# A change to a kernel

A Trainium2 kernel in Tile for eight cores. Each change is traced through the code before it is run; then its result is given, and at the end why.

## The inputs

From the reference program:

~~~python
D_MODEL = 1024
BATCH = 1
SEQ = 512
DEPTH = 1
CHUNK = 64
EPS = 1e-6
A_HEADS = 8
A_HEAD_DIM = 64
A_WIDTH = A_HEADS * A_HEAD_DIM
KV_RANK = 128
IDX_HEADS = 4
IDX_DIM = 64
TOPK_MAX = 256
Q_BLOCK = 128
S5_WIDTH = 512
S5_GROUP = 16
S5_GROUPS = S5_WIDTH // S5_GROUP
S5_STATE = 64
DT_MIN = 0.001
DT_MAX = 0.1
C_HEADS = 4
C_HEAD_DIM = 128
C_WIDTH = C_HEADS * C_HEAD_DIM
C_CONV = 4
D_FF = 2816
FFN_CONV = 3
N_BRANCH = 3
IN_SPLITS = (A_WIDTH, KV_RANK, IDX_HEADS * IDX_DIM, IDX_DIM, IDX_HEADS,
             S5_WIDTH,
             3 * C_WIDTH, C_WIDTH, C_HEADS, C_HEADS,
             N_BRANCH * D_MODEL)
N_IN = (A_WIDTH + KV_RANK + IDX_HEADS * IDX_DIM + IDX_DIM + IDX_HEADS + S5_WIDTH
        + 3 * C_WIDTH + C_WIDTH + 2 * C_HEADS + N_BRANCH * D_MODEL)
kernel_name = 'hybrid_dsa_s5_gdn_encoder'
_first_inputs = setup_float32
_narrow_inputs = setup_float32
~~~

The reference program's inputs, by name, type and shape, before any split over the cores:

~~~text
x: bfloat16 [1, 512, 1024]
attn_norm_g: bfloat16 [1, 1024]
w_in: bfloat16 [1, 1024, 6604]
kv_norm_g: bfloat16 [1, 128]
w_uk: bfloat16 [1, 128, 8, 64]
w_uv: bfloat16 [1, 128, 8, 64]
w_proj_a: bfloat16 [1, 512, 1024]
s5_a_re: bfloat16 [1, 32, 64]
s5_a_im: bfloat16 [1, 32, 64]
s5_log_dt: bfloat16 [1, 32]
s5_b_re: bfloat16 [1, 32, 64, 16]
s5_b_im: bfloat16 [1, 32, 64, 16]
s5_c_re: bfloat16 [1, 32, 16, 64]
s5_c_im: bfloat16 [1, 32, 16, 64]
s5_d: bfloat16 [1, 512]
w_glu: bfloat16 [1, 512, 512]
w_proj_b: bfloat16 [1, 512, 1024]
gdn_conv_w: bfloat16 [1, 4, 1536]
gdn_a_log: bfloat16 [1, 4]
gdn_dt_bias: bfloat16 [1, 4]
gdn_norm_g: bfloat16 [1, 128]
w_proj_c: bfloat16 [1, 512, 1024]
w_out: bfloat16 [1, 1024, 1024]
ffn_norm_g: bfloat16 [1, 1024]
w_up: bfloat16 [1, 1024, 5632]
ffn_conv_w: bfloat16 [1, 3, 5632]
w_down: bfloat16 [1, 2816, 1024]
final_norm_g: bfloat16 [1024]
~~~

## The kernel

This version passes the check below. Parts that the changes do not touch are left out, as marked.

~~~python
import numpy as np
import ml_dtypes
import concourse.bass as bass
import concourse.tile as tile
from concourse import mybir
AF = mybir.ActivationFunctionType
OP = mybir.AluOpType
AX = mybir.AxisListType
BF = mybir.dt.bfloat16
F32 = mybir.dt.float32
I32 = mybir.dt.int32
GROUPS = [list(range(8))]
ALL = ("core_a", "core_b", "hbm")
EPS = 1e-6
NEG = -1.0e30
SEL = -3.0e38
_DBG = None
TAGS = {'x': 'x', 'wout0': 'x', 'dsend': 'x', 'xT': 'xT', 'wout1': 'xT', 'drecv': 'xT', 'xg': 'xg', 'h2a': 'xg', 'wgt': 'wgt', 'wdn': 'wgt', 'whl': 'whl', 'wup': 'whl', 'wik2': 'wik2', 'Pn': 'wik2', 'PTt': 'widx', 'oall': 'wpab', 'wpab': 'wpab', 'hid': 'dgw', 'dgf': 'csel_s', 'gtall': 'xo', 'N_0': 'GB', 'NT_0': 'dm', 'N_1': 'E2', 'PT_2': 'N1T', 'Fm': 'N1', 'FTn': 'PT_0', 'F2T': 'NT_1', 'R': 'wk_', 'W': 'wq_', 'Y': 'wzv', 'x1': 'ci0', 'x1g': 'ci1', 'acc0': 'ct', 'acc1': 'ct2', 'gt': 'tk0', 'eq': 'tk1', 'ysend': 'KT', 'gsnd': 'dgw', 'Z': 'dgw', 'gsend': 'ci0', 'gall': 'kq', 'junk': 'wik2', 'x1r': 'ik', 'acc2': 'attn', 'tg': 'W1', 'yg': 'W2', 'oc': 'W1T', 'sq1': 'W2T', 'h2': 'toep', 'ssg': 'sc0', 'xf': 'rstdB', 'osnd': 'PT_1', 'wt': 'kq', 'warm': 'zs', 'sq1_': 'Bc_', 'Bc': 'Bc_', 'tB': 'tB', 'wt2': 'rr', 'X1': 'th', 'X2': 'fx', 'Gh': 'ct', 'r8': 'ct2', 'osq': 'decay', 'Xn': 'ci1', 'olat': 'E', 'oa': 'N_2', 'Qt': 'N_2', 'junk2': 'junk2', 'ckr': 'ct', 'hx': 'wpab', 'junk3': 'dgw', 'sp': 'wik2', 'spf': 'spf', 'gb': 'dg', 'dg': 'dg'}
def input_shard_spec():
    return {
        "s5_a_re": (None, ALL, None),
        "s5_a_im": (None, ALL, None),
        "s5_log_dt": (None, ALL),
        "s5_b_re": (None, ALL, None, None),
        "s5_b_im": (None, ALL, None, None),
        "s5_c_re": (None, ALL, None, None),
        "s5_c_im": (None, ALL, None, None),
        "s5_d": (None, ALL),
        "w_down": (None, ALL, None),
    }
def dbg(tc, name, ap):
    if _DBG is not None:
        _DBG(tc, name, ap)
def _const_bf():
    i = np.arange(128)
    same64 = (i[:, None] // 64) == (i[None, :] // 64)
    same16 = (i[:, None] // 16) == (i[None, :] // 16)
    ident = np.eye(128)
    U = ((i[:, None] <= i[None, :]) & same64).astype(np.float32)
    maskneg = np.where(same64 & (i[:, None] >= i[None, :]), 0.0, -30000.0)
# ... lines 41 to 65 left out
def _const_core():
    c = np.zeros((8, 128, 260), np.float32)
    for r in range(8):
        m = np.where(np.arange(512) < 64 * (r + 1), 0.0, NEG)
        for h in range(2):
            c[r, 64 * h:64 * h + 64, 0:256] = m[256 * h:256 * h + 256]
            c[r, 64 * h:64 * h + 64, 256 + r // 2] = 1.0
    return c.reshape(1024, 260)
def kernel(tc, ins, outs):
    nc = tc.nc
    out = outs[0]
    V, A, P, T, S = nc.vector, nc.scalar, nc.gpsimd, nc.tensor, nc.sync
# ... lines 78 to 81 left out
    with tc.block(schedule_with_timeline_sim=True):
        with tc.sbuf_pool(name="sb", bufs=1) as sb, tc.sbuf_pool(name="wk", bufs=2) as wk, \
                tc.psum_pool(name="ps", bufs=1) as pp:
            def psb(dtype=F32, shape=(128, 512), tag="o"):
                return pp.tile(list(shape), dtype, name="ps_" + tag, tag=tag, bufs={"g": 3, "o": 4, "l": 1}[tag])
            def psg(dtype=F32, shape=(128, 512)):
                return psb(dtype, shape, "g")
            def st(shape, dtype, name):
                return sb.tile(list(shape), dtype, name=name, tag=TAGS.get(name, name))
            def a2a(dst, src, stream, pat="R p S f -> S p R f"):
                kw = {"repeat": pat} if pat.startswith("R p f") else {"rearrange": pat}
                with tc.collective(replica_groups=GROUPS, shared_outs=[dst], sems=1, stream=stream) as cc:
                    (recv,) = cc.sems
                    inc = cc.remote_dma_broadcast_einops(dst, src, remote_sem=recv, **kw)
                    cc.wait_inc(recv, inc, acquire=[dst])
# ... lines 97 to 134 left out
            def wload(name, off, w, mul=None):
                t = st([128, 8, w], BF, name)
                sl = slice(off, off + w) if mul is None else bass.ds(mul + off, w)
                S.dma_start(out=t[:], in_=w_in[:, sl].rearrange("(k p) c -> p k c", p=128))
                return t
# ... lines 140 to 216 left out
            def rows_to_bcast(col, tag):
                p = psb(tag=tag)
                dg = st([128, 4, 128], F32, "dg")
                P.tensor_tensor(dg[:], identf[:].unsqueeze(1).to_broadcast([128, 4, 128]), col.unsqueeze(2).to_broadcast([128, 4, 128]), op=OP.mult)
                T.matmul(p[:], lhsT=ones_f[:], rhs=dg[:].rearrange("p a b -> p (a b)"), start=True, stop=True)
                return p
            def proj(w, p):
                for k in range(8):
                    T.matmul(p[:], lhsT=w[:, k, :], rhs=xg[:, k, :], start=(k == 0), stop=(k == 7))
                return p
# ... lines 227 to 268 left out
            NL, NR, NC = 9, 17, 81
# ... lines 270 to 315 left out
            rkq = st([128, 8], F32, "rkq")
            def conv_branch(i, w, row):
                V.tensor_tensor(dgw[:, 4 * row:4 * row + 4, :], ident.unsqueeze(1).to_broadcast([128, 4, 128]),
                                smt[:, 17 + 4 * row:21 + 4 * row].unsqueeze(2).to_broadcast([128, 4, 128]), op=OP.mult)
                ci = st([128, 515], BF, "ci%d" % i)
                P.memset(ci[:, 0:3], 0.0)
                p = proj(w, psg())
                (A.copy if i == 0 else V.tensor_copy)(ci[:, 3:515], p[:])
                wi = 64 if i == 2 else 128
                p = psg()
                for j in range(4):
                    lt = dgw[:, 4 * row + j, :] if i < 2 else dgw[:, 4 * row + j, 64:128]
                    T.matmul(p[0:wi, :], lhsT=lt, rhs=ci[:, j:j + 512], start=(j == 0), stop=(j == 3))
                co = st([wi, 512], BF, "co%d" % i)
                A.activation(co[:], p[0:wi, :], AF.Silu, bias=zk[0:wi])
                if i == 2:
                    A.activation(zs[:], ci[0:64, 3:515], AF.Silu, bias=zk[0:64])
                return co
            def norms(i, src_):
                pn_ = psg(F32, (128, 4))
                sq = wk.tile([128, 512], BF, name="sq", tag="t1")
                V.tensor_tensor(sq[:], src_[:], src_[:], op=OP.mult)
                for n in range(4):
                    T.matmul(pn_[:, n:n + 1], lhsT=sq[:, n * 128:(n + 1) * 128], rhs=ones_b[:, 0:1], start=True, stop=True)
                V.tensor_scalar(rkq[:, 4 * i:4 * i + 4], pn_[:], EPS, None, op0=OP.add)
                P.tensor_tensor(rkq[:, 4 * i:4 * i + 4], rkq[:, 4 * i:4 * i + 4], mh4[:, 0:4], op=OP.pow)
                return rkq[:, 4 * i:4 * i + 4]
# ... lines 343 to 374 left out
            for h in range(4):
                for i in range(16):
                    T.matmul(piq[0:64, h * 64:(h + 1) * 64], lhsT=widx[:, i % 8, 128 + h * 64:192 + h * 64],
                             rhs=sp[:, 1, i // 8, i % 8, :], start=(i == 0), stop=(i == 15))
            iq = st([64, 4, 64], F32, "iq")
            A.copy(iq[:].rearrange("p h t -> p (h t)"), piq[0:64, 0:256])
            piw = psb(F32, (128, 4))
            for q in range(2):
                for i in range(16):
                    T.matmul(piw[q * 64:q * 64 + 64, 0:4], lhsT=sp[:, 1, i // 8, i % 8, :],
                             rhs=widx[:, i % 8, 448:452], start=(i == 0), stop=(i == 15))
            iw = st([128, 4], F32, "iw")
            V.tensor_copy(iw[:], piw[:, 0:4])
            sc = [st([128, 256], F32, "sc0"), st([128, 256], F32, "sc1")]
            cur = core[:, 0:256]
            for h in range(4):
                p = psb(F32, (128, 256))
                for q in range(2):
                    T.matmul(p[q * 64:q * 64 + 64, :], lhsT=iq[:, h, :], rhs=ik[:, q * 256:(q + 1) * 256], start=True, stop=True)
                r = wk.tile([128, 256], F32, name="relu", tag="t1")
                A.activation(r[:], p[:], AF.Relu)
                V.scalar_tensor_tensor(sc[h % 2][:], r[:], iw[:, h:h + 1], cur, op0=OP.mult, op1=OP.add)
                cur = sc[h % 2][:]
            dbg(tc, "score", cur)
            vs = conv_branch(2, wzv, 2)
            qs = conv_branch(1, wq_, 0)
            rq = norms(1, qs)
            TWO_PI = 2.0 * np.pi
            C1 = 6.28125
            C2 = float(TWO_PI - C1)
            MAGIC = 12582912.0
            PIC = float(np.pi) * 0.9999999
            thf = th[:].rearrange("p a b -> p (a b)")
            kq = st([128, 4 * NC], F32, "kq")
            rr = st([128, 4 * NC], F32, "rr")
            fx = st([128, 4 * NC], F32, "fx")
            V.tensor_scalar(kq[:], thf, 1.0 / TWO_PI, MAGIC, op0=OP.mult, op1=OP.add)
            V.tensor_scalar(kq[:], kq[:], -MAGIC, None, op0=OP.add)
            V.scalar_tensor_tensor(rr[:], kq[:], -C1, thf, op0=OP.mult, op1=OP.add)
            V.scalar_tensor_tensor(rr[:], kq[:], -C2, rr[:], op0=OP.mult, op1=OP.add)
            V.tensor_scalar(fx[:], rr[:], float(np.pi / 2), -TWO_PI, op0=OP.is_gt, op1=OP.mult)
            V.scalar_tensor_tensor(fx[:], rr[:], float(np.pi / 2), fx[:], op0=OP.add, op1=OP.add)
            V.tensor_scalar(rr[:], rr[:], PIC, -PIC, op0=OP.min, op1=OP.max)
            V.tensor_scalar(fx[:], fx[:], PIC, -PIC, op0=OP.min, op1=OP.max)
            sn = st([128, 4, NC], F32, "sn")
            cs = st([128, 4, NC], F32, "cs")
            A.activation(sn[:].rearrange("p a b -> p (a b)"), rr[:], AF.Sin, bias=zk[:])
            A.activation(cs[:].rearrange("p a b -> p (a b)"), fx[:], AF.Sin, bias=zk[:])
            fs = st([128, 5, 4], F32, "fs")
            bk, bk2, bkg, rqs, qg = [fs[:, i, :] for i in range(5)]
            V.tensor_tensor(bk, beta[:], rk, op=OP.mult)
            V.tensor_tensor(bk2, bk, rk, op=OP.mult)
            V.tensor_tensor(bkg, bk2, eg[:], op=OP.mult)
            V.tensor_scalar(rqs, rq, float(128.0 ** -0.5), None, op0=OP.mult)
            V.tensor_tensor(qg, rqs, eg[:], op=OP.mult)
            pG = psg()
            pQ = psg()
            for n in range(4):
                sl = slice(n * 128, (n + 1) * 128)
                T.matmul(pG[:, sl], lhsT=ks[:, sl], rhs=ks[:, sl], start=True, stop=True)
            GB = st([128, 4, 128], BF, "GB")
            for n in range(4):
                A.activation(GB[:, n, :], pG[:, n * 128:(n + 1) * 128], AF.Copy, scale=bk2[:, n:n + 1])
            N1 = st([128, 4, 128], BF, "N1")
            E = st([128, 4, 128], BF, "E")
            V.tensor_tensor(N1[:], GB[:], dm[:], op=OP.mult)
            V.tensor_tensor(E[:], GB[:], de[:], op=OP.mult)
            def act_scale(o, i, s, _, op0):
                A.activation(o, i, AF.Copy, scale=s)
            def mm4(pairs, add=None):
                p = psg()
                for n in range(4):
                    sl = slice(n * 128, (n + 1) * 128)
                    T.matmul(p[:, sl], lhsT=pairs[0][:, n, :], rhs=pairs[1][:, n, :], start=True, stop=(add is None))
                    if add is not None:
                        T.matmul(p[:, sl], lhsT=ident, rhs=add[:, n, :], start=False, stop=True)
                return p
            def ev(p, name, eng):
                d = st([128, 4, 128], BF, name)
                if eng is A:
                    A.copy(d[:].rearrange("p a b -> p (a b)"), p[:])
                else:
                    V.tensor_copy(d[:].rearrange("p a b -> p (a b)"), p[:])
                return d
            def tp4(src_, name, eng):
                p = psg(BF, (128, 512))
                for n in range(4):
                    T.transpose(p[:, n * 128:(n + 1) * 128], src_(n), ident)
                return ev(p, name, eng)
            N1T = tp4(lambda n: N1[:, n, :], "N1T", V)
            PT = st([128, 4, 128], BF, "PT1")
            V.tensor_tensor(PT[:], N1T[:], ident.unsqueeze(1).to_broadcast([128, 4, 128]), op=OP.add)
            N, NT = N1, N1T
            for lev in range(3):
                pn = mm4((NT, N))
                N2 = ev(pn, "N_%d" % lev, A if lev == 2 else V)
                if lev < 2:
                    pnt = mm4((N, NT))
                    NT2 = ev(pnt, "NT_%d" % lev, A)
                pp_ = mm4((N2, PT), add=PT)
                PT = ev(pp_, "PT_%d" % lev, A)
                N, NT = N2, NT2
            pt4 = psb(BF, (128, 64))
            T.transpose(pt4[:, 0:32], smB[:], ident[0:32, 0:32])
            smb = st([128, 32], F32, "smb")
            V.tensor_copy(smb[:], pt4[:, 0:32])
            g_ffn, g_kv = smb[:, 8:16], smb[:, 16:17]
            R = st([128, 4, 192], BF, "R")
            kd = st([128, 4, 128], BF, "kd")
            pk = psb(BF, (128, 512))
            for n in range(4):
                T.transpose(pk[:, n * 128:(n + 1) * 128], ks[:, n * 128:(n + 1) * 128], ident)
            pv = psb(BF, (128, 512))
            for n in range(4):
                T.transpose(pv[:, n * 64:(n + 1) * 64], vs[:, n * 128:(n + 1) * 128], ident[0:64, 0:64])
            for n in range(4):
                A.activation(R[:, n, 0:64], pv[:, n * 64:(n + 1) * 64], AF.Copy, scale=bk[:, n:n + 1])
                (V.tensor_scalar if n % 2 else act_scale)(R[:, n, 64:192], pk[:, n * 128:(n + 1) * 128], bkg[:, n:n + 1], None, op0=OP.mult)
                A.activation(kd[:, n, :], pk[:, n * 128:(n + 1) * 128], AF.Copy, scale=kdl[:, n:n + 1])
            for n in range(4):
                sl = slice(n * 128, (n + 1) * 128)
                T.matmul(pQ[:, sl], lhsT=qs[:, sl], rhs=ks[:, sl], start=True, stop=True)
            attn = st([128, 4, 128], BF, "attn")
            for n in range(4):
                V.scalar_tensor_tensor(attn[:, n, :], pQ[:, n * 128:(n + 1) * 128], rqs[:, n:n + 1], decay[:, n, :], op0=OP.mult, op1=OP.mult)
            attnT = tp4(lambda n: attn[:, n, :], "attnT", A)
            p = rows_to_bcast(qg, "g")
            qdT = st([128, 512], BF, "qdT")
            V.tensor_tensor(qdT[:], qs[:], p[:], op=OP.mult)
            pF = mm4((PT, E))
            Fm = ev(pF, "Fm", A)
            pFT = mm4((E, PT))
            FTn = st([128, 4, 128], BF, "FTn")
            V.tensor_scalar(FTn[:].rearrange("p a b -> p (a b)"), pFT[:], -1.0, None, op0=OP.mult)
            pF2 = mm4((Fm, FTn))
            F2T = st([128, 4, 128], BF, "F2T")
            A.activation(F2T[:].rearrange("p a b -> p (a b)"), pF2[:], AF.Copy, scale=-1.0)
            def mm192(lt, rhs, name, add=False):
                d = st([128, 4, 192], BF, name)
                for hh in range(2):
                    p = psg(F32, (128, 384))
                    for n in (0, 1):
                        nn = hh * 2 + n
# ... lines 518 to 526 left out
            Y = mm192(PT, R, "Y")
            Z = mm192(F2T, Y, "Z", add=True)
            W = mm192(FTn, Z, "W", add=True)
# ... lines 530 to 550 left out
            for n in range(8):
                j, h = n // 2, n % 2
                hs = slice(64 * h, 64 * h + 64)
                if n < 7:
                    pS = psg(F32, (128, 64))
                    T.matmul(pS[:], lhsT=kd[hs, j, :], rhs=W[hs, j, 0:64], start=True, stop=(n == 0))
                    if n > 0:
                        T.matmul(pS[:], lhsT=Xn[:, h * 4 + j, :], rhs=Sb[:], start=False, stop=True)
                    Sf2 = wk.tile([128, 64], F32, name="Sf")
                    Sb2 = wk.tile([128, 64], BF, name="Sb")
# ... lines 561 to 566 left out
                if n > 0:
                    T.matmul(pO[0:64, n * 64:(n + 1) * 64], lhsT=Sb[:], rhs=Qt[:, n * 64:(n + 1) * 64], start=True, stop=False)
                T.matmul(pO[0:64, n * 64:(n + 1) * 64], lhsT=W[:, j, 0:64], rhs=attnT[:, j, 64 * h:64 * h + 64], start=(n == 0), stop=True)
                if n < 7:
                    Sf, Sb = Sf2, Sb2
            gsend = st([64, 8, 2, 64], BF, "gsend")
            osq = st([64, 512], BF, "osq")
            A.activation(osq[:], pO[0:64, :], AF.Square)
            V.scalar_tensor_tensor(gsend[:, :, 0, :], pO[0:64, :].rearrange("p (a b) -> p a b", a=8), smb[0:64, 17:18], zs[:].rearrange("p (a b) -> p a b", a=8), op0=OP.mult, op1=OP.mult)
            p = psg()
            T.matmul(p[0:64, :], lhsT=ones_b[0:64, 0:64], rhs=osq[:], start=True, stop=True)
            A.copy(gsend[:, :, 1, :], p[0:64, :].rearrange("p (a b) -> p a b", a=8))
            dbg(tc, "gsend", gsend[:])
            pck = psb()
            for n in range(4):
                for k in range(8):
                    T.matmul(pck[:, n * 128:(n + 1) * 128], lhsT=xg[:, k, n * 128:(n + 1) * 128], rhs=widx[:, k, 0:128], start=(k == 0), stop=(k == 7))
            ckr = st([128, 4, 128], F32, "ckr")
            V.tensor_copy(ckr[:].rearrange("p a b -> p (a b)"), pck[:])
            ssc = st([128, 4], F32, "ssc")
            junk2 = st([128, 512], BF, "junk2")
            for n in range(4):
                A.activation(junk2[:, 0:128], ckr[:, n, :], AF.Square, accum_out=ssc[:, n:n + 1])
            rsc = st([128, 4], F32, "rsc")
            P.tensor_scalar(rsc[:], ssc[:], 1.0 / 128, EPS, op0=OP.mult, op1=OP.add)
            P.tensor_tensor(rsc[:], rsc[:], mh4[:, 0:4], op=OP.pow)
            ckv = st([128, 4, 128], BF, "ckv")
            P.tensor_tensor(ckv[:], ckr[:], rsc[:].unsqueeze(2).to_broadcast([128, 4, 128]), op=OP.mult)
            p = psb(BF, (128, 512))
            for n in range(4):
                T.transpose(p[:, n * 128:(n + 1) * 128], ckv[:, n, :], ident)
            ckT = st([128, 512], BF, "ckT")
            A.copy(ckT[:], p[:])
# ... lines 600 to 604 left out
            p = psb(BF, (64, 128))
            T.transpose(p[:], wuk[:], ident)
            wukT = st([64, 128], BF, "wukT")
            A.copy(wukT[:], p[:])
            gk8 = st([128, 1], F32, "gk8")
            P.tensor_scalar(gk8[:], g_kv, 0.125, None, op0=OP.mult)
            p = psb()
            T.matmul(p[:], lhsT=wukT[:], rhs=qaT[:], start=True, stop=True)
            qsend = st([128, 512], BF, "qsend")
            A.activation(qsend[:], p[:], AF.Copy, scale=gk8[:])
            qlat = st([128, 8, 64], BF, "qlat")
            a2a(qlat[:], qsend[:].rearrange("p (s f) -> p s f", s=8), "q")
            sgn = st([128, 2], F32, "sgn")
            P.memset(sgn[0:64, 0:1], 1.0)
            P.memset(sgn[64:128, 0:1], -1.0)
            P.memset(sgn[0:64, 1:2], -1.0)
            P.memset(sgn[64:128, 1:2], 1.0)
            AR = st([128, 4, NR], F32, "AR")
            AI = st([128, 4, NR], F32, "AI")
            P.tensor_tensor(AR[:], mg[:], cs[:, :, 0:NR], op=OP.mult)
            P.tensor_tensor(AI[:], mg[:], sn[:, :, 0:NR], op=OP.mult)
            f4 = st([128, 8, 4], F32, "f4")
            den, nre, fre, fim, tt = [f4[:, i, :] for i in range(5)]
            V.tensor_tensor(den, a_re, a_re, op=OP.mult)
            V.tensor_tensor(tt, a_im, a_im, op=OP.mult)
            V.tensor_tensor(den, den, tt, op=OP.add)
# ... lines 631 to 639 left out
            V.tensor_tensor(fim, fim, tt, op=OP.subtract)
            V.scalar_tensor_tensor(fim, fim, sgn[:, 1:2], den, op0=OP.mult, op1=OP.mult)
            Bc = st([128, 4, 16], F32, "Bc")
            Bs = st([128, 4, 16], F32, "Bs")
            tB = st([128, 4, 16], F32, "tB")
            freB = fre.unsqueeze(2).to_broadcast([128, 4, 16])
            fimB = fim.unsqueeze(2).to_broadcast([128, 4, 16])
            P.tensor_tensor(Bc[:], br[:], freB, op=OP.mult)
            P.tensor_tensor(tB[:], bi[:], fimB, op=OP.mult)
            P.tensor_tensor(Bc[:], Bc[:], tB[:], op=OP.add)
            P.tensor_tensor(Bs[:], bi[:], freB, op=OP.mult)
            P.tensor_tensor(tB[:], br[:], fimB, op=OP.mult)
            P.tensor_tensor(Bs[:], Bs[:], tB[:], op=OP.subtract)
            Bcb = st([128, 4, 16], BF, "Bcb")
            P.tensor_copy(Bcb[:], Bc[:])
            AIs = st([128, 4, 8], F32, "AIs")
            P.tensor_scalar(AIs[:], AI[:, :, NL:NR], sgn[:, 1:2], None, op0=OP.mult)
            Bsg = st([128, 4, 16], F32, "Bsg")
            P.tensor_scalar(Bsg[:], Bs[:], sgn[:, 0:1], None, op0=OP.mult)
            pc = psb(BF, (128, 512))
            for q in range(2):
                T.transpose(pc[:, q * 64:(q + 1) * 64], cn[:, q].rearrange("p a b -> p (a b)"), ident[0:64, 0:64])
            K12 = st([128, 2, 4, 16], F32, "K12")
            V.tensor_scalar(K12[:, 0].rearrange("p a b -> p (a b)"), pc[:, 0:64], sgn[:, 0:1], None, op0=OP.mult)
            V.tensor_copy(K12[:, 1].rearrange("p a b -> p (a b)"), pc[:, 64:128])
            CA = st([128, 4, NL, 16], BF, "CA")
            CQ = st([128, 4, 8, 16], BF, "CQ")
            ct = st([128, 4, NL, 16], F32, "ct")
            ct2 = st([128, 4, NL, 16], F32, "ct2")
            def b4(t, lo, hi, ax):
                sh = [128, 4, hi - lo, 16]
                return t[:, :, lo:hi].unsqueeze(3).to_broadcast(sh)
            def m4(t, w):
                return t.unsqueeze(2).to_broadcast([128, 4, w, 16])
            P.tensor_tensor(ct[:], b4(AR, 0, 9, 0), m4(K12[:, 0], 9), op=OP.mult)
            P.tensor_tensor(ct2[:], b4(AI, 0, 9, 0), m4(K12[:, 1], 9), op=OP.mult)
            P.tensor_tensor(CA[:], ct[:], ct2[:], op=OP.subtract)
            W1 = st([128, 4, 8, 16], BF, "W1")
            W2 = st([128, 4, 8, 16], BF, "W2")
            wt = st([128, 4, 8, 16], F32, "wt")
            wt2 = st([128, 4, 8, 16], F32, "wt2")
            P.tensor_tensor(wt[:], b4(AR, NL, NR, 0), m4(Bc[:], 8), op=OP.mult)
            P.tensor_tensor(wt2[:], b4(AIs, 0, 8, 0), m4(Bs[:], 8), op=OP.mult)
            P.tensor_tensor(W1[:], wt[:], wt2[:], op=OP.add)
            P.tensor_tensor(wt[:], b4(AR, NL, NR, 0), m4(Bsg[:], 8), op=OP.mult)
            P.tensor_tensor(wt2[:], b4(AI, NL, NR, 0), m4(Bc[:], 8), op=OP.mult)
            P.tensor_tensor(W2[:], wt[:], wt2[:], op=OP.add)
            P.tensor_tensor(wt[:], b4(AR, 1, 9, 0), m4(K12[:, 1], 8), op=OP.mult)
            P.tensor_tensor(wt2[:], b4(AI, 1, 9, 0), m4(K12[:, 0], 8), op=OP.mult)
            P.tensor_tensor(wt[:], wt[:], wt2[:], op=OP.add)
            A.activation(CQ[:], wt[:], AF.Copy, scale=-1.0)
            Wt = []
            for dst, nm in ((W1, "W1T"), (W2, "W2T")):
                p = psb(BF, (128, 512))
                for g in range(4):
                    T.transpose(p[:, g * 128:(g + 1) * 128], dst[:, g].rearrange("p a b -> p (a b)"), ident)
                d = st([128, 4, 128], BF, nm)
                A.copy(d[:].rearrange("p a b -> p (a b)"), p[:])
                Wt.append(d)
            p = psb()
            for g in range(4):
                T.matmul(p[0:16, g * 128:(g + 1) * 128], lhsT=Bcb[:, g, :], rhs=CA[:, g, 0:8, :].rearrange("p a b -> p (a b)"), start=True, stop=True)
            KT = st([16, 4, 128], BF, "KT")
            A.copy(KT[:].rearrange("p a b -> p (a b)"), p[0:16, :])
            toep = st([128, 4, 128], BF, "toep")
            P.memset(toep[:], 0.0)
            for l in range(8):
                S.dma_start(out=toep[16 * l:16 * l + 16, :, 16 * l:128], in_=KT[:, :, 0:128 - 16 * l])
            pU = psb()
            for g in range(4):
                for l in range(8):
                    T.matmul(pU[:, g * 64:(g + 1) * 64], lhsT=zsel[64:128, g, 112 - 16 * l:240 - 16 * l], rhs=uT[64:128, l, :], start=(l == 0), stop=(l == 7))
            Uc = st([128, 4, 64], BF, "Uc")
            A.copy(Uc[:].rearrange("p a b -> p (a b)"), pU[:, 0:256])
            pX = psb()
            for q in range(2):
                for g in range(4):
                    T.matmul(pX[:, (q * 4 + g) * 64:(q * 4 + g + 1) * 64], lhsT=Wt[q][:, g, :], rhs=Uc[:, g, :], start=True, stop=True)
            X1 = st([128, 4, 64], F32, "X1")
            X2 = st([128, 4, 64], F32, "X2")
            pXv = pX[:].rearrange("p (q g c) -> p q g c", q=2, g=4)
            V.tensor_tensor(X1[:], pXv[:, 0], cs[:, :, NR:], op=OP.mult)
            V.tensor_tensor(X2[:], pXv[:, 1], sn[:, :, NR:], op=OP.mult)
            V.tensor_tensor(X1[:], X1[:], X2[:], op=OP.add)
            r8 = st([128, 4, 64], F32, "r8")
            P.tensor_copy(r8[:], mg[:, :, 8:9].to_broadcast([128, 4, 64]))
            P.memset(r8[:, :, 0:1], 0.0)
            Gh = st([128, 4, 64], F32, "Gh")
            V.tensor_tensor_scan(Gh[:].rearrange("p a b -> p (a b)"), r8[:].rearrange("p a b -> p (a b)"), X1[:].rearrange("p a b -> p (a b)"), 0.0, op0=OP.mult, op1=OP.add)
            Pp = st([128, 4, 64], BF, "Pp")
            Qp = st([128, 4, 64], BF, "Qp")
# ... lines 731 to 754 left out
            yall = yall_[64:128]
            a2a(yall, ysend[:].rearrange("p (s f) -> p s f", s=8), "y")
            src_ = cur
            w2 = [st([128, 256], F32, "tk0"), st([128, 256], F32, "tk1")]
            L = st([128, 128], F32, "L")
            Lx = st([128, 128], F32, "Lx")
# ... lines 761 to 768 left out
            V.tensor_tensor(lm[:, 0:127], L[:, 0:127], Lx[:, 126::-1], op=OP.min)
            th1 = st([128, 8], F32, "th1")
            V.tensor_reduce(th1[:, 0:1], lm[:, 0:127], axis=AX.X, op=OP.max)
            V.scalar_tensor_tensor(th1[:, 1:2], th1[:, 0:1], L[:, 127:128], Lx[:, 127:128], op0=OP.max, op1=OP.max)
            thr = th1[:, 1:2]
            gt = st([128, 256], F32, "gt")
            eq = st([128, 256], F32, "eq")
            V.tensor_scalar(gt[:], cur, thr, 0.0, op0=OP.is_gt, op1=OP.add, accum_out=th1[:, 2:3])
            V.tensor_scalar(eq[:], cur, thr, 0.0, op0=OP.is_equal, op1=OP.add, accum_out=th1[:, 3:4])
            pcn = psb(F32, (128, 8))
            T.matmul(pcn[:, 0:2], lhsT=pairf, rhs=th1[:, 2:4], start=True, stop=True)
            V.scalar_tensor_tensor(th1[:, 4:5], pcn[:, 1:2], th1[:, 3:4], h1f[:, 0:1], op0=OP.subtract, op1=OP.mult)
            V.scalar_tensor_tensor(th1[:, 5:6], pcn[:, 0:1], -1.0, th1[:, 4:5], op0=OP.mult, op1=OP.subtract)
            V.tensor_scalar(th1[:, 6:7], th1[:, 5:6], 128.0, None, op0=OP.add)
            cum = st([128, 256], F32, "cum")
            V.tensor_tensor_scan(cum[:], ones_f[:, 0:1].to_broadcast([128, 256]), eq[:], 0.0, op0=OP.mult, op1=OP.add)
            V.scalar_tensor_tensor(cum[:], cum[:], th1[:, 6:7], eq[:], op0=OP.is_le, op1=OP.mult)
            V.tensor_tensor(gt[:], gt[:], cum[:], op=OP.add)
            bias = st([128, 256], BF, "bias")
            core0 = st([128, 256], F32, "core0")
            P.tensor_scalar(core0[:], core[:, 0:256], NEG, None, op0=OP.add)
            V.scalar_tensor_tensor(bias[:], gt[:], -NEG, core0[:], op0=OP.mult, op1=OP.add)
            dbg(tc, "bias", bias[:])
            gsnd = st([128, 8, 3, 64], BF, "gsnd")
            for b in range(3):
                p = psb()
                for k in range(8):
                    T.matmul(p[:], lhsT=wgt[:, k, b, :], rhs=xg[:, k, :], start=(k == 0), stop=(k == 7))
                A.activation(gsnd[:, :, b, :], p[:].rearrange("p (s f) -> p s f", s=8), AF.Tanh, scale=0.5)
            gtall = st([128, 8, 3, 64], BF, "gtall")
            a2a(gtall[:].rearrange("p r b f -> p r (b f)"), gsnd[:].rearrange("p s b f -> p s (b f)"), "t")
            gall = st([64, 8, 128], BF, "gall")
            a2a(gall[:], gsend[:].rearrange("p s a f -> p s (a f)"), "g")
            wpab = st([128, 8, 1024], BF, "wpab")
            wpcg = st([128, 8, 1024], BF, "wpcg")
            S.dma_start(out=wpcg[64:128, :, 0:512], in_=ins["w_glu"][0].rearrange("(r p) c -> p r c", p=64))
            S.dma_start(out=wpab[0:64], in_=ins["w_proj_b"][0].rearrange("(r p) c -> p r c", p=64))
            S.dma_start(out=wpab[64:128], in_=ins["w_proj_a"][0].rearrange("(r p) c -> p r c", p=64))
            S.dma_start(out=wpcg[0:64], in_=ins["w_proj_c"][0].rearrange("(r p) c -> p r c", p=64))
            wp = [wpab[64:128], wpab[0:64], wpcg[0:64]]
            wglu = wpcg[64:128, :, 0:512]
            wouts = []
            for q in range(2):
                t = st([128, 4, 1024], BF, "wout%d" % q)
                S.dma_start(out=t[:], in_=ins["w_out"][0][q * 512:(q + 1) * 512].rearrange("(k p) c -> p k c", p=128))
                wouts.append(t)
            wup = st([128, 8, 2, 352], BF, "wup")
            for gv in range(2):
                S.dma_start(out=wup[:, :, gv, :], in_=ins["w_up"][0][:, bass.ds(pid * 352 + gv * 2816, 352)].rearrange("(k p) c -> p k c", p=128))
            fgb = st([128, 512], BF, "fgb")
            for q in range(2):
                S.dma_start(out=fgb[q * 64:q * 64 + 64, 0:512], in_=ins["final_norm_g"][q * 512:(q + 1) * 512].unsqueeze(0).partition_broadcast(64))
            wdn = st([128, 3, 1024], BF, "wdn")
            S.dma_start(out=wdn[:, 0:2, :], in_=ins["w_down"][0][0:256].rearrange("(k p) c -> p k c", p=128))
            S.dma_start(out=wdn[0:96, 2, :], in_=ins["w_down"][0][256:352])
            Pn = st([128, 4, 512], BF, "Pn")
            for j in range(4):
                p = psb()
                T.matmul(p[:], lhsT=qlat[:, 2 * j:2 * j + 2, :].rearrange("p a b -> p (a b)"), rhs=ckT[:], start=True, stop=False)
                for q in range(2):
                    T.matmul(p[:, q * 256:(q + 1) * 256], lhsT=pairm[:, q, :], rhs=bias[:], start=False, stop=(q == 1))
                mx = wk.tile([128, 1], F32, name="mx")
                V.tensor_reduce(mx[:], p[:], axis=AX.X, op=OP.max, negate=True)
                sm_ = wk.tile([128, 1], F32, name="smm")
                pe = wk.tile([128, 512], BF, name="pe", tag="t1")
                A.activation(pe[:], p[:], AF.Exp, bias=mx[:], accum_out=sm_[:])
                V.reciprocal(sm_[:], sm_[:])
                V.tensor_scalar(Pn[:, j, :], pe[:], sm_[:], None, op0=OP.mult)
            PTt = st([128, 4, 512], BF, "PTt")
            for kt in range(4):
                p = psb(BF, (128, 512))
                for j in range(4):
                    T.transpose(p[:, j * 128:(j + 1) * 128], Pn[:, j, kt * 128:(kt + 1) * 128], ident)
                if kt % 2 == 0:
                    V.tensor_copy(PTt[:, kt, :], p[:])
                else:
                    A.copy(PTt[:, kt, :], p[:])
            p = psb()
            for kt in range(4):
                T.matmul(p[:], lhsT=ckv[:, kt, :], rhs=PTt[:, kt, :], start=(kt == 0), stop=(kt == 3))
            olat = st([128, 512], BF, "olat")
            A.activation(olat[:], p[:], AF.Copy, scale=g_kv)
            p = psb()
# ... lines 852 to 860 left out
            FT = [(0, 128), (128, 128), (256, 96)]
# ... lines 862 to 872 left out
            for r2 in range(8):
                for r in range(8):
                    T.matmul(p[64:128, r2 * 64:(r2 + 1) * 64], lhsT=wglu[:, r, r2 * 64:(r2 + 1) * 64], rhs=yall[:, r, :], start=(r == 0), stop=(r == 7))
            tg = st([128, 512], BF, "tg")
            A.activation(tg[64:128, :], p[64:128, :], AF.Tanh, scale=0.5)
            yg = st([64, 8, 64], BF, "yg")
            V.scalar_tensor_tensor(yg[:].rearrange("p a b -> p (a b)"), tg[64:128, :], 1.0, yall.rearrange("p a b -> p (a b)"), op0=OP.add, op1=OP.mult)
            acc = [st([128, 8, 64], F32, "acc0"), st([128, 8, 64], F32, "acc1"), st([128, 8, 64], BF, "acc2")]
            def branch(bi_, b, o):
                p = psb()
                for d in range(8):
                    for r in range(8):
                        T.matmul(p[:, d * 64:(d + 1) * 64], lhsT=wp[b][:, r, d * 128:(d + 1) * 128], rhs=o[:, r, :], start=(r == 0), stop=(r == 7))
                if bi_ == 0:
                    V.scalar_tensor_tensor(acc[0][:], gtall[:, :, b, :], 1.0, p[:].rearrange("p (d t) -> p d t", d=8), op0=OP.add, op1=OP.mult)
                    P.tensor_scalar(acc[0][:], acc[0][:], 0.5, None, op0=OP.mult)
                else:
                    t = wk.tile([128, 8, 64], F32, name="mixt", tag="t2")
                    V.scalar_tensor_tensor(t[:], gtall[:, :, b, :], 1.0, p[:].rearrange("p (d t) -> p d t", d=8), op0=OP.add, op1=OP.mult)
                    V.tensor_tensor(acc[bi_][:], acc[bi_ - 1][:], t[:], op=OP.add)
            branch(0, 1, yg)
            branch(1, 0, oa)
            gv4 = gall[:].rearrange("p (h f) (a t) -> p h f a t", f=2, a=2)
            ssg = st([64, 4, 64], F32, "ssg")
            V.tensor_tensor(ssg[:], gv4[:, :, 0, 1, :], gv4[:, :, 1, 1, :], op=OP.add)
            rg = st([64, 4, 64], BF, "rg")
            A.activation(rg[:], ssg[:], AF.Abs_reciprocal_sqrt, scale=1.0 / 128, bias=c_eps[0:64])
            oc = st([64, 8, 64], BF, "oc")
            for f in range(2):
                V.tensor_tensor(oc[:].rearrange("p (h f) t -> p h f t", f=2)[:, :, f, :], gv4[:, :, f, 0, :], rg[:], op=OP.mult)
            dbg(tc, "oc", oc[:])
            dbg(tc, "yg", yg[:])
            branch(2, 2, oc)
            mix = acc[2]
            p = psb()
            for d in range(8):
                for k in range(8):
                    T.matmul(p[:, d * 64:(d + 1) * 64], lhsT=wouts[k // 4][:, k % 4, d * 128:(d + 1) * 128], rhs=mix[:, k, :], start=(k == 0), stop=(k == 7))
            x1 = st([128, 8, 64], F32, "x1")
            V.scalar_tensor_tensor(x1[:], p[:].rearrange("p (a b) -> p a b", a=8), 0.5, xoT[:], op0=OP.mult, op1=OP.add)
            dbg(tc, "x1", x1[:])
            sq1 = st([128, 8, 64], BF, "sq1")
            A.activation(sq1[:], x1[:], AF.Square)
            x1g = st([128, 8, 64], F32, "x1g")
            V.tensor_tensor(x1g[:], x1[:], g_ffn.unsqueeze(2).to_broadcast([128, 8, 64]), op=OP.mult)
            p = psb(F32, (128, 64))
            for k in range(8):
                T.matmul(p[:], lhsT=ones_b[:], rhs=sq1[:, k, :], start=(k == 0), stop=(k == 7))
            rl = st([128, 64], F32, "rl")
            A.activation(rl[:], p[:], AF.Abs_reciprocal_sqrt, scale=1.0 / 1024, bias=c_eps)
# ... lines 923 to 933 left out
            for i, (o, w) in enumerate(FT):
                pcv = []
                for gv in range(2):
# ... lines 937 to 939 left out
                    ci = wk.tile([128, 514], BF, name="fci%d" % gv, tag="fci")
# ... lines 941 to 949 left out
                sg = wk.tile([128, 512], BF, name="sg", tag="t1")
# ... lines 951 to 986 left out
~~~

## The check

Each version is built for the chip and then run in the instruction-level simulator with its race detector on. The run must end, and the outputs must be finite and agree with the reference within bounds. A version can fail by a data race, a semaphore race, a deadlock, NaN or inf, wrong values, a read of memory that it has not written, or a refusal by the build. The simulator fills memory that was never written with NaN and refuses most reads of bytes that still belong to an earlier tile. Tile gives a tile its slot at its first write; tiles of one tag take their slots in the order in which the code first writes them, while other ready work may be reordered; a deadlock over slots is found when the kernel is built.

## Change 1, to the kernel above

~~~diff
--- before.py
+++ after.py
@@ -15,7 +15,7 @@
 NEG = -1.0e30
 SEL = -3.0e38
 _DBG = None
-TAGS = {'x': 'x', 'wout0': 'x', 'dsend': 'x', 'xT': 'xT', 'wout1': 'xT', 'drecv': 'xT', 'xg': 'xg', 'h2a': 'xg', 'wgt': 'wgt', 'wdn': 'wgt', 'whl': 'whl', 'wup': 'whl', 'wik2': 'wik2', 'Pn': 'wik2', 'PTt': 'widx', 'oall': 'wpab', 'wpab': 'wpab', 'hid': 'dgw', 'dgf': 'csel_s', 'gtall': 'xo', 'N_0': 'GB', 'NT_0': 'dm', 'N_1': 'E2', 'PT_2': 'N1T', 'Fm': 'N1', 'FTn': 'PT_0', 'F2T': 'NT_1', 'R': 'wk_', 'W': 'wq_', 'Y': 'wzv', 'x1': 'ci0', 'x1g': 'ci1', 'acc0': 'ct', 'acc1': 'ct2', 'gt': 'tk0', 'eq': 'tk1', 'ysend': 'KT', 'gsnd': 'dgw', 'Z': 'dgw', 'gsend': 'ci0', 'gall': 'kq', 'junk': 'wik2', 'x1r': 'ik', 'acc2': 'attn', 'tg': 'W1', 'yg': 'W2', 'oc': 'W1T', 'sq1': 'W2T', 'h2': 'toep', 'ssg': 'sc0', 'xf': 'rstdB', 'osnd': 'PT_1', 'wt': 'kq', 'warm': 'zs', 'sq1_': 'Bc_', 'Bc': 'Bc_', 'tB': 'tB', 'wt2': 'rr', 'X1': 'th', 'X2': 'fx', 'Gh': 'ct', 'r8': 'ct2', 'osq': 'decay', 'Xn': 'ci1', 'olat': 'E', 'oa': 'N_2', 'Qt': 'N_2', 'junk2': 'junk2', 'ckr': 'ct', 'hx': 'wpab', 'junk3': 'dgw', 'sp': 'wik2', 'spf': 'spf', 'gb': 'dg', 'dg': 'dg'}
+TAGS = {'x': 'x', 'wout0': 'x', 'dsend': 'x', 'xT': 'xT', 'wout1': 'xT', 'drecv': 'xT', 'xg': 'xg', 'h2a': 'xg', 'wgt': 'wgt', 'wdn': 'wgt', 'whl': 'whl', 'wup': 'whl', 'wik2': 'wik2', 'Pn': 'wik2', 'PTt': 'widx', 'oall': 'wpab', 'wpab': 'wpab', 'hid': 'dgw', 'dgf': 'csel_s', 'gtall': 'xo', 'N_0': 'GB', 'NT_0': 'dm', 'N_1': 'E2', 'PT_2': 'N1T', 'Fm': 'N1', 'FTn': 'PT_0', 'F2T': 'NT_1', 'R': 'wk_', 'W': 'wq_', 'Y': 'wzv', 'x1': 'ci0', 'x1g': 'ci1', 'acc0': 'ct', 'acc1': 'ct2', 'gt': 'tk0', 'eq': 'tk1', 'ysend': 'KT', 'gsnd': 'dgw', 'Z': 'dgw', 'gsend': 'ci0', 'gall': 'ik', 'junk': 'wik2', 'x1r': 'ik', 'acc2': 'attn', 'tg': 'W1', 'yg': 'W2', 'oc': 'W1T', 'sq1': 'W2T', 'h2': 'toep', 'ssg': 'sc0', 'xf': 'rstdB', 'osnd': 'PT_1', 'wt': 'kq', 'warm': 'zs', 'sq1_': 'Bc_', 'Bc': 'Bc_', 'tB': 'tB', 'wt2': 'rr', 'X1': 'th', 'X2': 'fx', 'Gh': 'ct', 'r8': 'ct2', 'osq': 'decay', 'Xn': 'ci1', 'olat': 'E', 'oa': 'N_2', 'Qt': 'N_2', 'junk2': 'junk2', 'ckr': 'ct', 'hx': 'wpab', 'junk3': 'dgw', 'sp': 'wik2', 'spf': 'spf', 'gb': 'dg', 'dg': 'dg'}
 def input_shard_spec():
     return {
         "s5_a_re": (None, ALL, None),
@@ -396,9 +396,6 @@
                 V.scalar_tensor_tensor(sc[h % 2][:], r[:], iw[:, h:h + 1], cur, op0=OP.mult, op1=OP.add)
                 cur = sc[h % 2][:]
             dbg(tc, "score", cur)
-            vs = conv_branch(2, wzv, 2)
-            qs = conv_branch(1, wq_, 0)
-            rq = norms(1, qs)
             TWO_PI = 2.0 * np.pi
             C1 = 6.28125
             C2 = float(TWO_PI - C1)
@@ -425,10 +422,7 @@
             V.tensor_tensor(bk, beta[:], rk, op=OP.mult)
             V.tensor_tensor(bk2, bk, rk, op=OP.mult)
             V.tensor_tensor(bkg, bk2, eg[:], op=OP.mult)
-            V.tensor_scalar(rqs, rq, float(128.0 ** -0.5), None, op0=OP.mult)
-            V.tensor_tensor(qg, rqs, eg[:], op=OP.mult)
             pG = psg()
-            pQ = psg()
             for n in range(4):
                 sl = slice(n * 128, (n + 1) * 128)
                 T.matmul(pG[:, sl], lhsT=ks[:, sl], rhs=ks[:, sl], start=True, stop=True)
@@ -474,6 +468,20 @@
                 pp_ = mm4((N2, PT), add=PT)
                 PT = ev(pp_, "PT_%d" % lev, A)
                 N, NT = N2, NT2
+            vs = conv_branch(2, wzv, 2)
+            qs = conv_branch(1, wq_, 0)
+            rq = norms(1, qs)
+            sgn = st([128, 2], F32, "sgn")
+            P.memset(sgn[0:64, 0:1], 1.0)
+            P.memset(sgn[64:128, 0:1], -1.0)
+            P.memset(sgn[0:64, 1:2], -1.0)
+            P.memset(sgn[64:128, 1:2], 1.0)
+            pc = psb(BF, (128, 512))
+            for q in range(2):
+                T.transpose(pc[:, q * 64:(q + 1) * 64], cn[:, q].rearrange("p a b -> p (a b)"), ident[0:64, 0:64])
+            K12 = st([128, 2, 4, 16], F32, "K12")
+            V.tensor_scalar(K12[:, 0].rearrange("p a b -> p (a b)"), pc[:, 0:64], sgn[:, 0:1], None, op0=OP.mult)
+            V.tensor_copy(K12[:, 1].rearrange("p a b -> p (a b)"), pc[:, 64:128])
             pt4 = psb(BF, (128, 64))
             T.transpose(pt4[:, 0:32], smB[:], ident[0:32, 0:32])
             smb = st([128, 32], F32, "smb")
@@ -491,6 +499,9 @@
                 A.activation(R[:, n, 0:64], pv[:, n * 64:(n + 1) * 64], AF.Copy, scale=bk[:, n:n + 1])
                 (V.tensor_scalar if n % 2 else act_scale)(R[:, n, 64:192], pk[:, n * 128:(n + 1) * 128], bkg[:, n:n + 1], None, op0=OP.mult)
                 A.activation(kd[:, n, :], pk[:, n * 128:(n + 1) * 128], AF.Copy, scale=kdl[:, n:n + 1])
+            V.tensor_scalar(rqs, rq, float(128.0 ** -0.5), None, op0=OP.mult)
+            V.tensor_tensor(qg, rqs, eg[:], op=OP.mult)
+            pQ = psg()
             for n in range(4):
                 sl = slice(n * 128, (n + 1) * 128)
                 T.matmul(pQ[:, sl], lhsT=qs[:, sl], rhs=ks[:, sl], start=True, stop=True)
@@ -577,6 +588,8 @@
             T.matmul(p[0:64, :], lhsT=ones_b[0:64, 0:64], rhs=osq[:], start=True, stop=True)
             A.copy(gsend[:, :, 1, :], p[0:64, :].rearrange("p (a b) -> p a b", a=8))
             dbg(tc, "gsend", gsend[:])
+            gall = st([64, 8, 128], BF, "gall")
+            a2a(gall[:], gsend[:].rearrange("p s a f -> p s (a f)"), "g")
             pck = psb()
             for n in range(4):
                 for k in range(8):
@@ -614,11 +627,6 @@
             A.activation(qsend[:], p[:], AF.Copy, scale=gk8[:])
             qlat = st([128, 8, 64], BF, "qlat")
             a2a(qlat[:], qsend[:].rearrange("p (s f) -> p s f", s=8), "q")
-            sgn = st([128, 2], F32, "sgn")
-            P.memset(sgn[0:64, 0:1], 1.0)
-            P.memset(sgn[64:128, 0:1], -1.0)
-            P.memset(sgn[0:64, 1:2], -1.0)
-            P.memset(sgn[64:128, 1:2], 1.0)
             AR = st([128, 4, NR], F32, "AR")
             AI = st([128, 4, NR], F32, "AI")
             P.tensor_tensor(AR[:], mg[:], cs[:, :, 0:NR], op=OP.mult)
@@ -656,12 +664,6 @@
             P.tensor_scalar(AIs[:], AI[:, :, NL:NR], sgn[:, 1:2], None, op0=OP.mult)
             Bsg = st([128, 4, 16], F32, "Bsg")
             P.tensor_scalar(Bsg[:], Bs[:], sgn[:, 0:1], None, op0=OP.mult)
-            pc = psb(BF, (128, 512))
-            for q in range(2):
-                T.transpose(pc[:, q * 64:(q + 1) * 64], cn[:, q].rearrange("p a b -> p (a b)"), ident[0:64, 0:64])
-            K12 = st([128, 2, 4, 16], F32, "K12")
-            V.tensor_scalar(K12[:, 0].rearrange("p a b -> p (a b)"), pc[:, 0:64], sgn[:, 0:1], None, op0=OP.mult)
-            V.tensor_copy(K12[:, 1].rearrange("p a b -> p (a b)"), pc[:, 64:128])
             CA = st([128, 4, NL, 16], BF, "CA")
             CQ = st([128, 4, 8, 16], BF, "CQ")
             ct = st([128, 4, NL, 16], F32, "ct")
@@ -705,6 +707,14 @@
             P.memset(toep[:], 0.0)
             for l in range(8):
                 S.dma_start(out=toep[16 * l:16 * l + 16, :, 16 * l:128], in_=KT[:, :, 0:128 - 16 * l])
+            gsnd = st([128, 8, 3, 64], BF, "gsnd")
+            for b in range(3):
+                p = psb()
+                for k in range(8):
+                    T.matmul(p[:], lhsT=wgt[:, k, b, :], rhs=xg[:, k, :], start=(k == 0), stop=(k == 7))
+                A.activation(gsnd[:, :, b, :], p[:].rearrange("p (s f) -> p s f", s=8), AF.Tanh, scale=0.5)
+            gtall = st([128, 8, 3, 64], BF, "gtall")
+            a2a(gtall[:].rearrange("p r b f -> p r (b f)"), gsnd[:].rearrange("p s b f -> p s (b f)"), "t")
             pU = psb()
             for g in range(4):
                 for l in range(8):
@@ -775,7 +785,7 @@
             eq = st([128, 256], F32, "eq")
             V.tensor_scalar(gt[:], cur, thr, 0.0, op0=OP.is_gt, op1=OP.add, accum_out=th1[:, 2:3])
             V.tensor_scalar(eq[:], cur, thr, 0.0, op0=OP.is_equal, op1=OP.add, accum_out=th1[:, 3:4])
-            pcn = psb(F32, (128, 8))
+            pcn = psg(F32, (128, 8))
             T.matmul(pcn[:, 0:2], lhsT=pairf, rhs=th1[:, 2:4], start=True, stop=True)
             V.scalar_tensor_tensor(th1[:, 4:5], pcn[:, 1:2], th1[:, 3:4], h1f[:, 0:1], op0=OP.subtract, op1=OP.mult)
             V.scalar_tensor_tensor(th1[:, 5:6], pcn[:, 0:1], -1.0, th1[:, 4:5], op0=OP.mult, op1=OP.subtract)
@@ -789,16 +799,6 @@
             P.tensor_scalar(core0[:], core[:, 0:256], NEG, None, op0=OP.add)
             V.scalar_tensor_tensor(bias[:], gt[:], -NEG, core0[:], op0=OP.mult, op1=OP.add)
             dbg(tc, "bias", bias[:])
-            gsnd = st([128, 8, 3, 64], BF, "gsnd")
-            for b in range(3):
-                p = psb()
-                for k in range(8):
-                    T.matmul(p[:], lhsT=wgt[:, k, b, :], rhs=xg[:, k, :], start=(k == 0), stop=(k == 7))
-                A.activation(gsnd[:, :, b, :], p[:].rearrange("p (s f) -> p s f", s=8), AF.Tanh, scale=0.5)
-            gtall = st([128, 8, 3, 64], BF, "gtall")
-            a2a(gtall[:].rearrange("p r b f -> p r (b f)"), gsnd[:].rearrange("p s b f -> p s (b f)"), "t")
-            gall = st([64, 8, 128], BF, "gall")
-            a2a(gall[:], gsend[:].rearrange("p s a f -> p s (a f)"), "g")
             wpab = st([128, 8, 1024], BF, "wpab")
             wpcg = st([128, 8, 1024], BF, "wpcg")
             S.dma_start(out=wpcg[64:128, :, 0:512], in_=ins["w_glu"][0].rearrange("(r p) c -> p r c", p=64))
@@ -823,7 +823,7 @@
             S.dma_start(out=wdn[0:96, 2, :], in_=ins["w_down"][0][256:352])
             Pn = st([128, 4, 512], BF, "Pn")
             for j in range(4):
-                p = psb()
+                p = psg()
                 T.matmul(p[:], lhsT=qlat[:, 2 * j:2 * j + 2, :].rearrange("p a b -> p (a b)"), rhs=ckT[:], start=True, stop=False)
                 for q in range(2):
                     T.matmul(p[:, q * 256:(q + 1) * 256], lhsT=pairm[:, q, :], rhs=bias[:], start=False, stop=(q == 1))
@@ -896,7 +896,9 @@
             ssg = st([64, 4, 64], F32, "ssg")
             V.tensor_tensor(ssg[:], gv4[:, :, 0, 1, :], gv4[:, :, 1, 1, :], op=OP.add)
             rg = st([64, 4, 64], BF, "rg")
-            A.activation(rg[:], ssg[:], AF.Abs_reciprocal_sqrt, scale=1.0 / 128, bias=c_eps[0:64])
+            eps2 = st([64, 1], F32, "eps2")
+            V.tensor_scalar(eps2[:], Pn[0:64, 3, 0:1], 0.0, EPS, op0=OP.mult, op1=OP.add)
+            A.activation(rg[:], ssg[:], AF.Abs_reciprocal_sqrt, scale=1.0 / 128, bias=eps2[:])
             oc = st([64, 8, 64], BF, "oc")
             for f in range(2):
                 V.tensor_tensor(oc[:].rearrange("p (h f) t -> p h f t", f=2)[:, :, f, :], gv4[:, :, f, 0, :], rg[:], op=OP.mult)
~~~

### Trace

1. The hunks, in order.
   - TAGS: `gall` goes from tag `kq` to `ik`.
   - `vs`, `qs`, `rq` (`conv_branch`, `norms`) leave the place after the scores. They land after the three-level loop, with `sgn`, `pc`, `K12` behind them.
   - `rqs`, `qg` and `pQ = psg()` move to just before the pQ matmuls.
   - `gall` and its "g" exchange follow `gsend`.
   - The old `sgn`, `pc`, `K12` lines go.
   - `gsnd` (`dgw`), `gtall` (`xo`) and exchange "t" move ahead of `pU`.
   - `pcn` and the four softmax banks go from PSUM tag o (4 slots) to g (3 slots).
   - `eps2` [64,1] F32 is new and replaces `c_eps[0:64]` as a bias.

2. `gall` under `ik`: would `kq` have kept working, and does `ik` fit? With the earlier write, `wt` (`'wt': 'kq'`) is first written after `gall`, while `gall` is read as late as `gv4`. CA is unaffected, but CQ, W1 and W2 need `wt`, and through `yall` they feed branch 0. The retag avoids that late hold. `gall` is 8*128*2 = 2048 bytes per partition. `ik` is read as `ik[:, q * 256:(q + 1) * 256]` for q = 0, 1 beside F32 `iq`, so 512 columns, 2048 bytes if F32. No growth shows.

3. Order within `ik`: the last printed reads of `ik` are the h = 3 score matmuls, ahead of `gall`. The third holder, `x1r`, is not printed. Its name ties it to `x1`, which is written after `branch(2, 2, oc)`, beyond both gv4 reads. The exchange names `shared_outs=[dst]` and `acquire=[dst]`, so the slot passes through the same mechanism as every other exchange. Its source `gsend` is complete: both halves `[:, :, 0, :]` and `[:, :, 1, :]` are written directly above. The next `ci0` holder, `x1`, comes much later.

4. Moved convolutions: does a weight slot change hands first? `conv_branch(2, wzv, 2)` reads `wzv`, whose successor `Y` follows. `conv_branch(1, wq_, 0)` reads `wq_`, whose successor `W` follows. `R` takes `wk_`, which these two calls do not read. dgw rows 8..11 and 0..3 are written and read before `Z` takes `dgw`. `ci1` passes to `Xn`, used only in the later recurrence. The loop tiles use `GB, dm, E2, N1T, PT_0, NT_1` and others, none of them inputs here.

5. Consumers of the moved values: vs is first read by the pv transposes, after its new place. `zs` is first read for `gsend`. `rq` fills rkq[:, 4:8], separate from the i = 0 columns behind `rk`. `rqs` and `qg` are written before the `attn` loop and `rows_to_bcast(qg, "g")`; the bk, bk2 and bkg lines between need neither. Every read has a prior writer.

6. PSUM g, three slots: trace the loop. Previously pQ was requested early, though first written late. Now lev 0 rotates pn, pnt, pp_, each closed by its `ev`. conv takes a projection bank, then a tap bank; norms takes one; pQ follows and is drained by four `attn` writes before `attnT`. Softmax j = 0..3 takes a fresh g bank each trip, finished by reduce and Exp; j = 3 waits for j = 0's bank, whose readers depend on nothing later. pcn is read by two VectorE instructions and freed. No cycle shows.

7. `sgn`, `pc`, `K12`: `cn` is not written in any printed line. Its writer must precede the old read; whether it also precedes the new one is unseen. sgn[:, 0:1] is written by two memsets covering all 128 partitions before the `K12` scale. The transposes fill columns 0..127 of pc, exactly what is read.

8. `gsnd` and `gtall`: the `dgw` predecessor `Z` is last read by `W`, much earlier. wgt's successor `wdn` and xg's `h2a` are written later. gtall needs `xo` released; xo's readers are not printed. A reader between the new and old places would itself not need `gtall`, whose first printed reader is `branch`, so it can still run. The softmax matmuls, now on tag g, no longer wait behind this block's tag-o banks.

9. `eps2`: `Pn[0:64, 3, 0:1]` was written at j = 3, and `wik2` has no printed later holder. Softmax values are finite, so 0*x + 1e-6 gives EPS on 64 partitions, matching the 64 of `rg`. A [P,1] bias is a pointer operand that the Trainium skill (ScalarE: Activation LUTs) allows. Growth is a few bytes.

10. Weighing: no printed line gives a fault. The riskiest new access is the remote write of `gall` into ik's slot, closed by the h = 3 score matmuls before it and `gv4` ahead of `x1`. Residual risk is the unseen `xo`, `cn` and `x1r` lines. The forecast is a pass.

Verdict before the run: it passes the check (chance of passing: 82 in 100).

### Result

The version passed the check.

## Why change 1 passed

A near version deadlocked:

~~~text
concourse.bass_interp.DeadlockException: Deadlock detected!
Tile h2a_1900 (needed by I-1902, InstRemoteDMABroadcastHostgenTriggerAnt from kernel.py::93) is waiting for a slot of tag 'xg' of pool 'sb' (bufs=1); all of that tag's slots are held by xg_207.
Tile oall_2094 (needed by I-2096, InstRemoteDMABroadcastHostgenTriggerAnt from kernel.py::93) is waiting for a slot of tag 'wpab' of pool 'sb' (bufs=1); all of that tag's slots are held by wpab_1411.
Tile fci0_1964 (needed by I-1965, InstMemset from kernel.py::943) is waiting for a slot of tag 'fci' of pool 'wk' (bufs=2); all of that tag's slots are held by fci0_1929, fci1_1945.
[cut]
~~~

From that version to this one:

~~~diff
--- before.py
+++ after.py
@@ -16,5 +16,5 @@
 SEL = -3.0e38
 _DBG = None
-TAGS = {'x': 'x', 'wout0': 'x', 'dsend': 'x', 'xT': 'xT', 'wout1': 'xT', 'drecv': 'xT', 'xg': 'xg', 'h2a': 'xg', 'wgt': 'wgt', 'wdn': 'wgt', 'whl': 'whl', 'wup': 'whl', 'wik2': 'wik2', 'Pn': 'wik2', 'PTt': 'widx', 'oall': 'wpab', 'wpab': 'wpab', 'hid': 'dgw', 'dgf': 'csel_s', 'gtall': 'xo', 'N_0': 'GB', 'NT_0': 'dm', 'N_1': 'E2', 'PT_2': 'N1T', 'Fm': 'N1', 'FTn': 'PT_0', 'F2T': 'NT_1', 'R': 'wk_', 'W': 'wq_', 'Y': 'wzv', 'x1': 'ci0', 'x1g': 'ci1', 'acc0': 'ct', 'acc1': 'ct2', 'gt': 'tk0', 'eq': 'tk1', 'ysend': 'KT', 'gsnd': 'dgw', 'Z': 'dgw', 'gsend': 'ci0', 'gall': 'kq', 'junk': 'wik2', 'x1r': 'ik', 'acc2': 'attn', 'tg': 'W1', 'yg': 'W2', 'oc': 'W1T', 'sq1': 'W2T', 'h2': 'toep', 'ssg': 'sc0', 'xf': 'rstdB', 'osnd': 'PT_1', 'wt': 'kq', 'warm': 'zs', 'sq1_': 'Bc_', 'Bc': 'Bc_', 'tB': 'tB', 'wt2': 'rr', 'X1': 'th', 'X2': 'fx', 'Gh': 'ct', 'r8': 'ct2', 'osq': 'decay', 'Xn': 'ci1', 'olat': 'E', 'oa': 'N_2', 'Qt': 'N_2', 'junk2': 'junk2', 'ckr': 'ct', 'hx': 'wpab', 'junk3': 'dgw', 'sp': 'wik2', 'spf': 'spf', 'gb': 'dg', 'dg': 'dg'}
+TAGS = {'x': 'x', 'wout0': 'x', 'dsend': 'x', 'xT': 'xT', 'wout1': 'xT', 'drecv': 'xT', 'xg': 'xg', 'h2a': 'xg', 'wgt': 'wgt', 'wdn': 'wgt', 'whl': 'whl', 'wup': 'whl', 'wik2': 'wik2', 'Pn': 'wik2', 'PTt': 'widx', 'oall': 'wpab', 'wpab': 'wpab', 'hid': 'dgw', 'dgf': 'csel_s', 'gtall': 'xo', 'N_0': 'GB', 'NT_0': 'dm', 'N_1': 'E2', 'PT_2': 'N1T', 'Fm': 'N1', 'FTn': 'PT_0', 'F2T': 'NT_1', 'R': 'wk_', 'W': 'wq_', 'Y': 'wzv', 'x1': 'ci0', 'x1g': 'ci1', 'acc0': 'ct', 'acc1': 'ct2', 'gt': 'tk0', 'eq': 'tk1', 'ysend': 'KT', 'gsnd': 'dgw', 'Z': 'dgw', 'gsend': 'ci0', 'gall': 'ik', 'junk': 'wik2', 'x1r': 'ik', 'acc2': 'attn', 'tg': 'W1', 'yg': 'W2', 'oc': 'W1T', 'sq1': 'W2T', 'h2': 'toep', 'ssg': 'sc0', 'xf': 'rstdB', 'osnd': 'PT_1', 'wt': 'kq', 'warm': 'zs', 'sq1_': 'Bc_', 'Bc': 'Bc_', 'tB': 'tB', 'wt2': 'rr', 'X1': 'th', 'X2': 'fx', 'Gh': 'ct', 'r8': 'ct2', 'osq': 'decay', 'Xn': 'ci1', 'olat': 'E', 'oa': 'N_2', 'Qt': 'N_2', 'junk2': 'junk2', 'ckr': 'ct', 'hx': 'wpab', 'junk3': 'dgw', 'sp': 'wik2', 'spf': 'spf', 'gb': 'dg', 'dg': 'dg'}
 def input_shard_spec():
     return {
~~~

The new version could most easily have broken at the early `gall` write, now directly after `gsend`. Tile hands a tag's slots over in the order of first writes; this rule is the checker's.

In the near version `gall` kept `'gall': 'kq'`, while `'wt': 'kq'` is first written later, in the `W1` block. So `wt` must wait until the last reader of `gall`, the `oc` multiplies through `gv4`, is done. But `'oc': 'W1T'`: `oc` cannot be written until tile `W1T` has been written and read, and that tile comes from transposes of `W1`, which is computed from `wt`. The cycle is `wt`, `gall`, `oc`, `W1T`, `W1`, `wt`.

Before the change, `gall` was written after `wt`, so that order held no cycle.

`'gall': 'ik'` removes the edge. The printed reads of `ik` end with the h = 3 score matmuls, and they do not need `wt`. The third holder, `x1r`, is not printed.

The near message names `h2a` on `xg`, `oall` on `wpab` and `fci0` on `fci`, not `gall` or `wt`, and it is cut. These are likely waits downstream; the retag is the only differing line, so the link to `kq` is firm, and every edge of the cycle above stands in printed lines. It was found while building, so nothing reached a chip.

The trace in hindsight. The forecast was right. Step 2 decided it: it saw that `wt` would queue behind `gall` under `kq`, and that "The retag avoids that late hold". It left the cycle unclosed: its route through `yall` to branch 0 does not release `gall`. What ties `gall`'s readers to `wt` is `oc` standing in tag `W1T`. Recounted: `gall` is 8*128*2 = 2048 bytes and two 256-column reads in F32 also make 2048; pcn has two VectorE readers; g has three slots. Steps 3, 7 and 8 leaned on left-out lines: `x1r`, the writer of `cn`, the readers of `xo`. The pass settles those doubts for this build and simulator run only.

To carry over. When a tile's first write moves ahead of another holder of its one-slot tag, follow the moved tile's last readers, including the tags of what they write, and check whether any needs the holder now queued behind it.
